# A change to a kernel

A Trainium2 kernel in raw Bass. Each change is traced through the code before it is run; then its result is given, and at the end why.

## The inputs

From the reference program:

~~~python
D_MODEL = 1024
BATCH = 1
SEQ = 512
DEPTH = 2
GRID_W = 64
CTX_LEN = 256
N_MIXERS = 2
N_FNET_LAYERS = (DEPTH + 1) // 2
N_RWKV_LAYERS = DEPTH // 2
N_VRES_LAYERS = N_RWKV_LAYERS - 1
FNET_GROUPS = 4
FNET_GROUP_DIM = D_MODEL // FNET_GROUPS
HEAD_SIZE = 64
N_HEADS = D_MODEL // HEAD_SIZE
D_DECAY_LORA = 64
D_AAA_LORA = 64
D_MV_LORA = 32
D_GATE_LORA = 128
N_DIRS = 2
N_EXPERTS = 16
D_EXPERT = 1024
CAPACITY_FACTOR = 2
NORM_EPS = 1e-6
LNX_EPS = 64e-5
HEAD_DIM = 64
N_GROUP_HEADS = 4
GROUP_WIDTH = N_GROUP_HEADS * HEAD_DIM
MIX_WIDTH = 4 * GROUP_WIDTH
MLA_Q_RANK = 256
MLA_KV_RANK = 128
MLA_NOPE = 64
MLA_ROPE = 32
MLA_V = 64
SWA_KV_HEADS = 2
SWA_WINDOW = 128
IDX_HEADS = 8
IDX_DIM = 32
DSA_TOPK = 256
FOX_HEADS = 4
D_FF = 4 * D_MODEL
ROPE_THETA = 10000.0
Q_BLOCK = 128
EPS = 1e-6
IN_WIDTH = sum(IN_SPLITS)
_drawn_inputs = setup_inputs
def setup_inputs(seed=0):
    out = dict(first_inputs(seed))
    for name, value in second_inputs(seed + 1).items():
        if name != "x":
            out[name + "_2"] = value
    return out
def setup_inputs(seed=0):
    import zlib
    import numpy as np
    out = dict(_drawn_inputs(seed))
    spreads = {}
    factors = {'ada_b': 3.033,
     'fnet_bo': 7.535,
     'rw_w1': 3.38,
     'rw_w2': 3.361,
     'rw_lnx_b': 8.0,
     'mla_q_norm_2': 8.0,
     'mla_kv_norm_2': 5.794,
     'swa_sinks_2': 8.0,
     'fox_b_f_2': 3.88}
    for name, (base, spread) in spreads.items():
        noise = np.random.default_rng([zlib.crc32(name.encode()), seed]).standard_normal(out[name].shape)
        drawn = base * np.exp(spread * noise) if base else spread * noise
        out[name] = __import__('jax').numpy.asarray(drawn.astype(out[name].dtype))
    for name, factor in factors.items():
        out[name] = (out[name] * factor).astype(out[name].dtype)
    return out
~~~

## The kernel

This version passes the check below. Parts that the changes do not touch are left out, as marked.

~~~python
import concourse.bass as bass
from concourse import mybir
from contextlib import ExitStack, contextmanager
import itertools
import math
import numpy as np
D = 1024
KT = D // 128
NX, NC = 512, 256
NE = 16
CAPX, CAPC = 2 * NX // NE, 2 * NC // NE
FILL = CAPX + CAPC
# ... lines 13 to 18 left out
CH, GC = 64, 4
NCH, NCX = (NX + NC) // CH, NX // CH
# ... lines 21 to 27 left out
for _name, _w in [("c", 16), ("ada_b", 96), ("norm_g", 32), ("fnet_bo", 8), ("final_g", 8), ("mix", 48),
                  ("rwp", 81), ("router", 256), ("layer2", 54), ("final2", 8)]:
# ... lines 30 to 34 left out
for _name, _w in [("ident", 128), ("ones", 128), ("headones", 128), ("iota_row", CAPX), ("rows", 6),
                  ("chunk", 780), ("level", 12 * CH), ("strict", 2 * CH), ("incl", 2 * CH),
                   ("eye2", CH)]:
# ... lines 38 to 42 left out
for _name, _w in [("cos64", 512), ("sin64", 512), ("cos32", 512), ("sin32", 512), ("rot64", 128), ("rot32", 128),
                  ("causal", 896), ("hide", 256), ("upto", 896)]:
# ... lines 45 to 47 left out
FN = {}
_n = 0
for _name, _w in [("C", 2 * 129), ("S", 2 * 128), ("cx", 2 * 257), ("cc", 129), ("sx", 2 * 255), ("sc", 127), ("alt", 386), ("w128", 1024)]:
# ... lines 51 to 59 left out
RK_PE, RK_DVE, RK_ACT, RK_POOL = [], [], [], []
LV_DVE, LV_ACT, LV_POOL = [], [], []
LEVELS, LOOPED = 6, 5
for _d in range(2):
# ... lines 64 to 100 stand in the diff
            RK_READ[_name][7] = [("dve", ("yf", _rest[0]))]
    elif _k == "kv":
        RK_READ[_name] = {(3, 0, 3)[_rest[1]]: [("dve", ("bc",) + _rest)]}
        if _rest[1]:
            RK_READ[_name][(None, 2, 4)[_rest[1]]] = [("dve", ("y",) + _rest)]
    elif _k in ("bc", "y"):
        RK_READ[_name] = {}
    elif _k == "sb":
        RK_READ[_name] = {_b: [("act", ("nt",) + _rest), ("act", ("ba",) + _rest)] for _b in (4, 5)}
    elif _k == "sk":
        RK_READ[_name] = {_b: [("dve", ("kt",) + _rest)] for _b in (0, 1)}
    elif _k == "L":
        _d, _l, _g = _rest
        RK_READ[_name] = {4 * _g + _b: [("lvd", ("T", _d, _l + 1, _g))] if _b < 2 else [("lva", ("HT", _d, _l + 1, _g))] for _b in range(4)}
    elif _k == "HT":
        RK_READ[_name] = {(2, 0)[_rest[2]] + _b: [("lvd", ("T", _rest[0], LEVELS, _rest[2]))] for _b in range(2)}
# ... lines 117 to 119 left out
        RK_READ[_name] = {RK_BANK[_k][_rest[-1] if _rest else 0]: [_by.get(_k, ("act", _name))]}
RK_FREE, _last = {}, {}
for _before in (1, 0):
    for _name in RK_PE:
        RK_FREE[_name] = {_b: [(_e, _s, _was - _before) for _e, _s in _steps] for _b in RK_READ[_name] if _b in _last
                          for _was, _steps in [_last[_b]]}
        for _b, _steps in RK_READ[_name].items():
# ... lines 127 to 165 left out
for _j, _name in enumerate(AT_PE):
    _k = _name[0]
    _b = {"L": _name[-1], "T": 4 + _name[-1] % 2 if _k == "T" else 0, "A": 6, "OT": 7}.get(_k, _j % 8)
# ... lines 169 to 171 left out
    if _name in (("uq", 2), ("uq", 3)):
# ... lines 173 to 181 left out
    def next(self, *name):
        at = place_in(self.order, name)
        n, self.last = at - self.last, at
        assert n > 0, name
        return n
# ... lines 187 to 197 left out
    def at(self, more=0):
        v = self.n + more
        for i, per in self.loops:
# ... lines 201 to 239 left out
        self.bank, self.width = 0, 8
# ... lines 241 to 244 left out
    def next(self, name):
        self.t[name].n += 1
        return self.t[name].at()
    def first_bank(self):
        self.bank = 0
# ... lines 250 to 265 left out
        for i, per in turn.loops:
# ... lines 267 to 269 left out
        at = self.slot()
# ... lines 271 to 286 left out
def build(nc, slabs_d, vecs_d, tabs1_d, tabs2_d, aux_d, lora_d, x_d, ctx_d, out_d, kv_d):
# ... lines 288 to 292 left out
    with stack:
# ... lines 294 to 306 left out
        PB = stack.enter_context(nc.psum_tensor("bank", [128, 8, 512], f32))
        P = [PB[:, i, :] for i in range(8)]
        slab_loaded = [sem(f"slab_loaded{s}") for s in range(2 * RING)]
        at_pe, at_dve, at_act, pe_steps = (sem(n) for n in ("at_pe", "at_dve", "at_act", "pe_steps"))
        rk_pe, rk_dve, rk_act, rk_pool = (sem(n) for n in ("rk_pe", "rk_dve", "rk_act", "rk_pool"))
# ... lines 312 to 324 left out
        class K:
            wrong = set()
            banks = P
# ... lines 328 to 347 left out
        rwp = vec("rwp").rearrange("p (q j) -> p q j", q=KT + 1)
# ... lines 349 to 399 left out
        index_float, gate = sb("index_float", [CAPX, 2])[:, :], sb("gate", [128, 1])[:, :]
# ... lines 401 to 430 left out
        ktile, o = cut(work, o, 768), o + 768
# ... lines 432 to 440 left out
        pp, o = cut(work, o, 10), o + 10
# ... lines 442 to 446 left out
        bd, o = cut(work, o, 768), o + 768
        kd, o = cut(work, o, 768), o + 768
        kn, o = cut(work, o, 768), o + 768
# ... lines 450 to 465 left out
        bonus, o = cut(work, o, 2, NX), o + 2 * NX
        assert o <= rw0 + 2 * KT * 768 + 3 * 768, o
        XT, TL = XX[:, 0, :, :], NL
        lw65, Lx65, Rev65 = (z.rearrange("p (c n) -> p c n", c=NCH) for z in (lw, Lx, Rev))
# ... lines 470 to 502 left out
        S, o = cut(work, o, HEADS, NX), o + HEADS * NX
# ... lines 504 to 508 left out
        of, rows_b = o2, {}
# ... lines 510 to 551 left out
        lows, sums, esink = ([cut(hcf, o + at + HEADS * j, HEADS) for j in range(2)] for at in (0, 8, 16))
        rstd2, final_inv, final_root = (PT[:, j, :] for j in range(3))
        OT = hx
# ... lines 555 to 557 left out
        TURN = {"cqi0": (Fm, 10, 32, None), "cqi1": (Fm, 11, 32, None), "cki": (Fm, 17, 32, None), "akr": (Fm, 16, 32, None),
# ... lines 559 to 592 left out
        def wide(what, half):
            if what == "r":
                return [(((2, 3, 0, 1), (6, 7, 2, 3))[half][m4], m4, NC, NX) for m4 in range(4)]
            return [(2 * m4 + q, m4, at, n) for m4 in range(4) for q, (at, n) in enumerate(((NC, NX), (0, NC)))]
        DECAY = -math.exp(-0.5)
        CHUNKED = "p (c n) -> p c n"
        def rk_done(engine, p, *name):
            order = {"pe": RK_PE, "dve": RK_DVE, "act": RK_ACT, "pool": RK_POOL}[engine]
            return {"pe": rk_pe, "dve": rk_dve, "act": rk_act, "pool": rk_pool}[engine], rk_count(order, p, name)
        def lv_done(engine, p, *name):
            order = {"lvd": LV_DVE, "lva": LV_ACT, "lvp": LV_POOL}[engine]
# ... lines 604 to 609 stand in the diff
        def factor_copies(name, kind):
            b, at = {"sb": 4, "sk": 0}[name], {"key": 128, "a": 384}[kind]
            return PB[:, b:b + 2, at:at + 128].rearrange("p x (c n) -> p x c n", c=2)
        PAIRED = "p (q i) n -> p q i n"
# ... lines 614 to 619 left out
        FIRST_PRE = (P[6], P[7]), (P[4], P[5])
# ... lines 621 to 623 left out
        def _(sp):
# ... lines 625 to 670 left out
            def load_keys(p):
                sp.dma_start(ktile, kv_d[0, p]).then_inc(k_loaded, 16)
# ... lines 673 to 691 left out
            with sp.Fori(0, KT) as p:
                sp.wait_ge(*rk_done("dve", p, "ksr"))
                load_keys(p + 1)
                sp.wait_ge(*rk_done("dve", p, "bonus"))
# ... lines 696 to 709 left out
        def _(pe):
# ... lines 711 to 812 left out
            def fn(name, a=None, n=None):
                lo, hi = FN[name]
# ... lines 815 to 874 left out
            def moe(l, ctx):
# ... lines 876 to 946 left out
                def experts(i, by_dma=False):
# ... lines 948 to 1048 left out
                    for half in range(2):
# ... lines 1050 to 1062 left out
                        if ctx:
                            ba, bb = bank(f"sc{half}a"), bank(f"sc{half}b")
# ... lines 1065 to 1122 left out
            def banks(p, *name, after=()):
                front, back = isinstance(p, int) and p < 0, isinstance(p, int) and p == KT
                freed = [(engine, before) + step for steps in RK_FREE[name].values() for engine, step, before in steps
                         if not (front and (step[0] in ("bonus", "res", "mv") or engine == "act" and step in RK_ACT[:RK_ACT.index(("pw", 0))])) and not (back and step[0] != "z")]
                for engine in ("dve", "act", "pool"):
                    order = {"dve": RK_DVE, "act": RK_ACT, "pool": RK_POOL}[engine]
                    last = max(((-step[1], place_in(order, step[2:])) for step in list(after) + freed if step[0] == engine), default=None)
                    if last:
                        pe.wait_ge(*rk_done(engine, p + last[0], *order[last[1] - 1]))
                for engine, order in (("lvd", LV_DVE), ("lva", LV_ACT), ("lvp", LV_POOL)):
                    last = max(((-step[1], place_in(order, step[2:])) for step in list(after) + freed if step[0] == engine), default=None)
                    if last and p + last[0] >= 0:
                        pe.wait_ge(*lv_done(engine, p + last[0], *order[last[1] - 1]))
                pe.sem_inc(pe_steps)
                return [P[b] for b in RK_READ[name]]
            def chunks(b):
                return range(GC * b, GC * b + GC)
            def turned_inverse(p, d, b, values=None):
# ... lines 1141 to 1143 left out
                for q, c in enumerate(chunks(b)):
                    m = turn2(out[:, q * CH:(q + 1) * CH], NT[d][:, c, :])
                    if values is not None:
                        mv = values_in(other, d, values, q)
                m.then_inc(rk_pe, rk.one("x0", d, b))
                if values is not None:
                    mv.then_inc(rk_pe, rk.one("mv", d, values))
            def turned_values(p):
                pe.wait_ge(v_loaded, p * 16 + 16)
                for h, cc in enumerate((range(0, 8), range(8, NCH))):
                    out, = banks(p, "vt", h)
# ... lines 1155 to 1167 stand in the diff
                at, n = ((0, NC), (NC, NX))[h]
                out, = banks(p, "kn", h, after=[("act", 0, "kq"), *[("act", 0, "pac", 0)] * (p < 0)])
                if p < 0:
                    out = FIRST_KEYS[h]
                mm(out[:, 0:n], headones, kn[:, at:at + n], 0, 1).then_inc(rk_pe, rk.next("kn", h))
            def head_sums(p, name, x, engine, step):
                out, = banks(p, name, after=[(engine, 0) + step])
                mm(out[:, :], headones, x, 0, 1).then_inc(rk_pe, rk.next(name))
            def gate_product(p):
                pe.wait_ge(g_loaded, p * 16 + 16)
                out, = banks(p, "gate", after=[("act", 0, "var")])
                mm(out[:, :], g2p, HG, 0, 1).then_inc(rk_pe, rk.next("gate"))
# ... lines 1180 to 1184 left out
            def last_values(p, d, b):
# ... lines 1186 to 1188 left out
                m.then_inc(rk_pe, rk.one("mv", d, b))
# ... lines 1190 to 1244 left out
            def inverse_times(p, d, b):
# ... lines 1246 to 1248 left out
                m.then_inc(rk_pe, rk.one("wu", d, b))
# ... lines 1250 to 1254 left out
            def chunk_products(p, d, b, beside=None):
# ... lines 1256 to 1266 left out
                m.then_inc(rk_pe, rk.one("ar", d, b))
                if beside is not None:
                    mo.then_inc(rk_pe, rk.one("kv", d, beside))
            def chunk_sums(p, d, b, beside=None):
                outs = [P[n] for n in RK_READ["kv", d, b]]
                pe.wait_ge(*rk_done("pe", p, "kv", d, b))
# ... lines 1273 to 1278 left out
                m.then_inc(rk_pe, rk.one("bc", d, b))
                if b:
# ... lines 1281 to 1285 left out
                    if beside is not None:
                        mo.then_inc(rk_pe, rk.one("kv", d, beside))
            for what, half in WIDE:
                pe.wait_ge(slab_loaded[me.slot()], me.landed())
                w = me.next_slab()
                if (what, half) == ("r", 1):
                    pe.wait_ge(*rk_done("act", -1, "pa", 0))
                for k in range(KT):
# ... lines 1294 to 1304 left out
                    if (what, half, k) == ("r", 0, 2):
                        pe.wait_ge(mix_drained, results)
                        lora_products(-1, 0)
                    if (what, half, k) == ("r", 0, 5):
                        key_sums(-1, 0)
                        key_sums(-1, 1)
                if what != "r":
                    pe.drain().then_inc(slab_used, 1)
# ... lines 1313 to 1326 stand in the diff
                    chain(p, a, next(steps))
                    turned_inverse(p, d, 1, 0)
                    chain(p, a, next(steps))
                    turned_inverse(p, d, 2, 1)
# ... lines 1331 to 1338 stand in the diff
                    last_level(p, d, 1)
                    chain(p, a, next(steps))
                    if d == 1:
                        head_sums(p, "var", sqs, "act", ("sq",))
# ... lines 1343 to 1353 left out
                    scores(p, a, 2)
                    if d == 0:
                        head_sums(p, "mean", Y, "dve", ("yf", 1))
                    else:
# ... lines 1358 to 1366 stand in the diff
            for j in range(1, NCH):
                chain(KT, 1, j)
                kept_warm(P[0], 1, 256)
            head_sums(KT, "mean", Y, "dve", ("yf", 1))
            kept_warm(P[0], 1)
            head_sums(KT, "var", sqs, "act", ("sq",))
# ... lines 1373 to 1406 left out
            with me.loop("layer", 2) as l:
# ... lines 1408 to 1466 left out
                def times_values(u, h):
# ... lines 1468 to 1471 left out
                    vt, vc = values(v, h)
# ... lines 1473 to 1649 left out
        def _(act):
# ... lines 1651 to 1661 left out
            def root(root, parts):
# ... lines 1663 to 1668 left out
                act.activation(root[:, 0:at], root[:, 0:at], ACT.Exp, scale=-0.5).then_inc(norm_act, me.add("na"))
# ... lines 1670 to 1685 left out
            for k in range(KT):
                act.activation(hx[:, k, 0:256], hx[:, k, 0:256], ACT.Identity, bias=mod[:, 0, 0, k, 0:1], scale=ghalf[:, k, 0:1])
                act.activation(hx[:, k, 257:512], hx[:, k, 257:512], ACT.Copy, scale=ghalf[:, k, 0:1]).then_inc(norm_act, me.add("na"))
# ... lines 1689 to 1773 left out
            for b, at, n, what in LORA:
                dst, func = {"w": (HW, ACT.Tanh), "a": (HA, ACT.Copy), "g": (HG, ACT.Sigmoid)}[what]
# ... lines 1776 to 1778 left out
            rk = Steps(RK_ACT)
            ONE = lambda z, n=GC: z.rearrange(CHUNKED, c=n)
            def copied(p, dst, src, *name, scale=1.0):
                act.wait_ge(*rk_done("pe", p, *({"nt": "sb", "ba": "sb"}.get(name[0], name[0]),) + name[1:]))
                act.activation(dst, src, ACT.Copy, scale=scale).then_inc(rk_act, rk.next(*name))
            def turned_values(p):
                copied(p, Vt[:, 0:8, :], ONE(rk_bank("vt", 0)[:, :], 8), "vt", 0)
# ... lines 1786 to 1803 stand in the diff
                act.activation(dst, bank, ACT.Ln, bias=bias, scale=scale).then_inc(rk_act, rk.next(*name))
            def key_logs(p):
                first, second = (rk_bank("kn", 0), rk_bank("kn", 1)) if p >= 0 else FIRST_KEYS
                logs(p, kn[:, 0:NC], first[:, 0:NC], eps[:, 0:1], 1.0, "kn", 0)
                logs(p, kn[:, NC:768], second[:, :], eps[:, 0:1], 1.0, "kn", 1)
            def key_roots(p):
                act.wait_ge(*rk_done("act", p, "kn", 1))
                act.activation(kn, kn, ACT.Exp, scale=-0.5).then_inc(rk_act, rk.next("kr"))
            def variance_logs(p):
                logs(p, sqs, rk_bank("var")[:, :], eps[:, 1:2], 1.0 / CH, "var")
            def variance_roots(p):
                act.wait_ge(*rk_done("act", p, "var"))
                act.activation(sqs, sqs, ACT.Exp, scale=-0.5).then_inc(rk_act, rk.next("rs"))
            def squares(p):
                act.wait_ge(*rk_done("dve", p, "cen"))
                act.activation(sqs, Yc, ACT.Square).then_inc(rk_act, rk.next("sq"))
            def affine(p):
                act.wait_ge(*rk_done("dve", p, "yn"))
                act.activation(Yc, Yc, ACT.Identity, bias=lnx[:, 1:2], scale=lnx[:, 0:1]).then_inc(rk_act, rk.next("aff"))
            def scanned(d):
                return (Lx65[:, :, 1:65], Lx65[:, :, 0:64]) if d == 0 else (Rev65[:, :, 0:64], Rev65[:, :, 1:65])
            def inverse_decays(p, d):
                act.wait_ge(*rk_done("dve", p, "scan", d))
                act.activation(E3.rearrange(CHUNKED, c=NCH), scanned(d)[0], ACT.Exp, scale=-DECAY).then_inc(rk_act, rk.next("e3", d))
            def earlier_decays(p, d):
                act.wait_ge(*rk_done("dve", p, "scan", d))
                act.activation(lw65[:, :, 1:65], scanned(d)[1], ACT.Exp, scale=DECAY).then_inc(rk_act, rk.next("elw", d))
            def own_decays(p, d):
                act.wait_ge(*rk_done("dve", p, "scan", d))
                act.activation(Ex.rearrange(CHUNKED, c=NCX), scanned(d)[0][:, GC:NCH, :], ACT.Exp, scale=DECAY)
                act.activation(ETa[d].unsqueeze(2), Lx65[:, :, 64:65], ACT.Exp, scale=DECAY).then_inc(rk_act, rk.next("exps", d))
# ... lines 1835 to 1840 left out
            def factors_turned(p, d, b):
                cs_ = slice(GC * b, GC * b + GC)
                act.wait_ge(*rk_done("pe", p, "sb", d, b))
                act.activation(BK[d][:, cs_, 0:CH].rearrange(PAIRED, i=2), factor_copies("sb", "key"), ACT.Copy, scale=-1.0)
                copied(p, AM[d][:, cs_, 0:CH].rearrange(PAIRED, i=2), factor_copies("sb", "a"), "ba", d, b)
            def inverse_copy(p, d, b):
                copied(p, WU[:, GC * b:GC * b + GC, :], ONE(rk_bank("wu", d, b)[:, :]), "wu", d, b, scale=0.5)
            def level_copies(p, d, l):
                for g in range(2):
                    act.wait_ge(*rk_done("pe", p, "L", d, l - 1, g))
                    act.activation(by_halves(NT[d], g), level_banks("HT", g), ACT.Copy).then_inc(lv_act, 1)
# ... lines 1852 to 1863 stand in the diff
                    own_decays(-1, 0)
                for b, m4, at, n in wide(what, half):
                    f = 4 * half + m4
                    dst = Rx[:, 1 + f, :] if what == "r" else {"k": Kst, "v": Vst}[what][:, f, at:at + n]
# ... lines 1868 to 1870 left out
                if what != "r" and half:
                    act.drain().then_inc(kv_staged, 1)
            act.wait_ge(v_loaded, 16)
            for b in range(3):
# ... lines 1875 to 1905 stand in the diff
                        variance_roots(p)
                    score_copy(p, a, 0)
                    factors_turned(p, a, 0)
                    inverse_copy(p, d, 0)
                    if d == 1:
                        affine(p)
                    inverse_copy(p, d, 1)
# ... lines 1913 to 1924 stand in the diff
            variance_roots(KT)
            affine(KT)
            tile_squares([(resx, sqx3)])
            root(rstd, [(P[7], NX)])
# ... lines 1929 to 1931 left out
            act.preload_act_table_set("natural_log_exp_and_others")
            def final_square(k):
                act.wait_ge(ex_drained, ex_dve(1, NE // 2 - 1, f"sx{k}"))
                act.activation(sq2[:, k, :], resx[:, k, :], ACT.Square).then_inc(final_squared, 1)
            def gained_square(k):
                act.activation(sq_gain[:, k, :], resx[:, k, :], ACT.Square, scale=vec("final_g")[:, k:k + 1]).then_inc(gain_squared, 1)
# ... lines 1938 to 1949 left out
            act.activation(final_root, final_inv, ACT.Exp, scale=-0.5).then_inc(norm_act, KT + 1)
            act.activation(final_inv, final_inv, ACT.Exp, scale=-1.0).then_inc(norm_act, KT)
            me.t["na"].n += 2 * KT + 1
            me.t["nd"].n += 2 * KT
            with me.loop("layer", 2) as l:
# ... lines 1955 to 1959 left out
                def copied(dst, src, *name, scale=1.0):
                    act.wait_ge(*at_done("pe", l, *name))
                    act.activation(dst, src, ACT.Copy, scale=scale).then_inc(at_act, ak.one(*name))
                def token_rows(dst, name, j, n):
                    copied(dst[:, 2 * j:2 * j + 2], at_bank(name, j)[:, 0:2 * n].rearrange("p (a n) -> p a n", a=2), name, j)
                def squared(name):
# ... lines 1966 to 1968 left out
                    act.activation(S[:, f, :], at_bank("x", name)[:, :], ACT.Square).then_inc(at_act, ak.one("x", name))
# ... lines 1970 to 2014 left out
                act.activation(S[:, 0:2, :], S[:, 0:2, :], ACT.Exp, scale=-0.5).then_inc(at_act, ak.one("root"))
# ... lines 2016 to 2070 left out
        def _(v):
# ... lines 2072 to 2084 left out
            def bc(x, *shape):
                return x.to_broadcast(list(shape))
# ... lines 2087 to 2173 left out
            def moe(l, ctx):
# ... lines 2175 to 2256 left out
                def experts(e, by_dma=False):
# ... lines 2258 to 2264 left out
                    if by_dma:
                        v.tensor_copy(gate, ex_bank(l, "putx")[:, 0:1]).then_inc(ex_drained, 1)
# ... lines 2267 to 2282 left out
                    for half in range(2):
# ... lines 2284 to 2287 left out
                        if by_dma:
                            v.tensor_scalar(ysx[:, at:at + 512], bx[:, :], gate, None, ALU.mult).then_inc(ex_drained, 1)
# ... lines 2290 to 2372 left out
            def parameters(p):
# ... lines 2374 to 2378 left out
                v.tensor_scalar(column(9), column(5), -1.0, 1.0, ALU.mult, ALU.add).then_inc(rk_dve, rk.next("pp"))
            def totals(p, d):
                v.wait_ge(*rk_done("act", p - 1 if d == 0 else p, "exps", d))
                v.tensor_copy(ETd[d], ETa[d]).then_inc(rk_dve, rk.one("et", d))
            def first_step(p, d, b):
                v.wait_ge(*rk_done("pe", p, "x0", d, b))
                v.tensor_tensor(TL[:, GC * b:GC * b + GC, :], rk_bank("x0", d, b)[:, 0:256].rearrange(CHUNKED, c=GC),
                                bc(levels[:, 1 - d, 0, :].unsqueeze(1), 128, GC, CH), ALU.mult).then_inc(lv_dve, 1)
            def step_of(p, d, l, g):
                v.wait_ge(*rk_done("pe", p, "L", d, l - 1, g))
                v.tensor_tensor(by_halves(TL, g), level_banks("H", g),
                                bc(levels[:, 1 - d, l, :].unsqueeze(1).unsqueeze(1), 128, 2, 3, CH), ALU.mult).then_inc(lv_dve, 1)
            def inverse(p, d, g):
                v.wait_ge(*rk_done("pe", p, "HT", d, LEVELS - 1, g))
                v.tensor_tensor(by_halves(XT, g), level_banks("last", g),
                                bc(eye2.unsqueeze(1).unsqueeze(1), 128, 2, 3, CH), ALU.add).then_inc(lv_dve, 1)
            def chain(p, d, j):
                v.wait_ge(*rk_done("pe", p, "z", d, j))
                if j < NCH - 1:
                    c = CHAIN[d][j]
                    v.scalar_tensor_tensor(Z[d], rk_bank("z", d, j)[:, 0:CH], ETd[d][:, c:c + 1], Bc[d][:, c, :], ALU.mult, ALU.add).then_inc(rk_dve, rk.next("z", d, j))
# ... lines 2400 to 2411 stand in the diff
            def decayed_sums(p, d):
                v.wait_ge(*rk_done("act", p, "elw", d))
                v.wait_ge(*rk_done("dve", p if d == 0 else p - 1, "kkn"))
                out, keys = arx[d][:, :, 0:4:3, :], kn[:, NC:768].rearrange("p (q i n) -> p q i n", i=2, n=CH)
                v.tensor_tensor(out, keys, lw65[:, GC:NCH, 1:65].rearrange(PAIRED, i=2), ALU.mult)
            def decayed_context(p, d):
                out, keys = arc[d][:, :, 0:3:2, :], kn[:, 0:NC].rearrange("p (q i n) -> p q i n", i=2, n=CH)
                v.tensor_tensor(out, keys, lw65[:, 0:GC, 1:65].rearrange(PAIRED, i=2), ALU.mult).then_inc(rk_dve, rk.next("ara", d))
# ... lines 2420 to 2423 left out
            def weighted_keys(p):
                v.wait_ge(*rk_done("pool", p, "ksm", 1))
                v.scalar_tensor_tensor(ksr, ksum, column(6), r_of(p + 1), ALU.mult, ALU.mult).then_inc(rk_dve, rk.one("ksr"))
            def masked_scores(p, d, b):
# ... lines 2428 to 2433 left out
                v.tensor_tensor(MT[d][:, cs_, :], p3[:, :, 0:CH], bc(tab("strict")[:, d * CH:(d + 1) * CH].unsqueeze(1), 128, GC, CH), ALU.mult).then_inc(rk_dve, rk.next("mt", d, b))
            def turned_keys(p, d, b):
                cs_ = slice(GC * b, GC * b + GC)
                v.wait_ge(*rk_done("pe", p, "sk", d, b))
                v.tensor_copy(BK[d][:, cs_, CH:128].rearrange(PAIRED, i=2), factor_copies("sk", "key")).then_inc(rk_dve, rk.next("kt", d, b))
            def centred(p):
                v.wait_ge(*rk_done("pe", p, "mean"))
                v.scalar_tensor_tensor(Yc, rk_bank("mean")[:, :], -1.0 / CH, Y, ALU.mult, ALU.add).then_inc(rk_dve, rk.next("cen"))
            def normed(p):
                v.wait_ge(*rk_done("act", p, "rs"))
                v.tensor_tensor(Yc, Yc, sqs, ALU.mult).then_inc(rk_dve, rk.next("yn"))
            def with_bonus(p):
                v.wait_ge(*rk_done("act", p, "aff"))
                v.tensor_tensor(Yc, Yc, bonus[:, (p - 1) % 2, :], ALU.add).then_inc(rk_dve, rk.next("res1"))
            def gated(p):
                v.wait_ge(*rk_done("pe", p, "gate"))
                v.wait_ge(*rk_done("dve", p, "res1"))
                v.tensor_tensor(r_of(p), Yc, rk_bank("gate")[:, :], ALU.mult).then_inc(rk_dve, rk.next("res"))
            def bonuses(p):
                v.wait_ge(*rk_done("pe", p, "bonus"))
                v.tensor_tensor(bonus[:, p % 2, :], rk_bank("bonus")[:, :], vtile[:, NC:768], ALU.mult).then_inc(rk_dve, rk.one("bonus"))
            def transitions(p, d, b):
                cs_, xb = slice(GC * b, GC * b + GC), slice(GC * b - GC, GC * b)
                v.wait_ge(*rk_done("pe", p, "ar", d, b))
# ... lines 2458 to 2461 left out
                v.tensor_tensor(At[d][:, cs_, :], p3[:, :, 0:CH], bc(eye2.unsqueeze(1), 128, GC, CH), ALU.add).then_inc(rk_dve, rk.one("ar", d, b))
            def additions(p, d, b):
                cs_ = slice(GC * b, GC * b + GC)
                v.wait_ge(*rk_done("pe", p, "bc", d, b))
                p3 = rk_bank("kv", d, b)[:, 0:256].rearrange(CHUNKED, c=GC)
                v.tensor_tensor(Bc[d][:, cs_, :], p3, bc(ETd[d][:, cs_].unsqueeze(2), 128, GC, CH), ALU.mult).then_inc(rk_dve, rk.one("bc", d, b))
                if b:
# ... lines 2469 to 2471 left out
                    if d == 0:
                        v.tensor_copy(y, p2).then_inc(rk_dve, rk.one("y", d, b))
                    else:
                        v.tensor_tensor(y, y, p2, ALU.add).then_inc(rk_dve, rk.one("y", d, b))
            def first_state(p, d):
                v.wait_ge(*rk_done("dve", p, "bc", d, 2))
                v.tensor_copy(Z[d], Bc[d][:, CHAIN[d][0], :]).then_inc(rk_dve, rk.one("zi", d))
# ... lines 2479 to 2506 left out
            for z in (Y, Yc, bonus[:, 0, :], bonus[:, 1, :]):
# ... lines 2508 to 2512 left out
            v.drain().then_inc(rk_dve, rk.rest())
            for p in range(KT):
                for d in range(2):
                    a = 1 - d
# ... lines 2517 to 2539 stand in the diff
                        chain(p, a, next(steps))
                    if d == 0:
                        weighted_keys(p)
# ... lines 2543 to 2560 left out
                    else:
                        with_bonus(p)
                        v.tensor_copy(lnx, lnxn).then_inc(rk_dve, rk.one("lnx"))
# ... lines 2564 to 2578 left out
            v.wait_ge(*rk_done("pool", KT - 1, "dec", 0, 2))
# ... lines 2580 to 2592 left out
            def pair_added(sq, squared, k):
                v.wait_ge(squared, k + 2)
                v.tensor_tensor(sq[:, k, :], sq[:, k, :], sq[:, k + 1, :], ALU.add).then_inc(final_added, 1)
# ... lines 2596 to 2606 left out
            with me.loop("layer", 2) as l:
                ak = Steps(AT_DVE)
                def taken(name, step):
                    dst, j, d, scale = TURN[name]
# ... lines 2611 to 2617 left out
                def joined(name):
                    dst, j, d, scale = TURN[name]
# ... lines 2620 to 2649 left out
                def rows_out(u):
# ... lines 2651 to 2657 left out
                    v.tensor_tensor(rowsO.rearrange("p (h n) -> p h n", h=HEADS), at_bank("A", u)[:, 0:256].rearrange("p (h n) -> p h n", h=HEADS),
                                    bc(sums[u % 2].unsqueeze(2), 128, HEADS, 64), ALU.mult).then_inc(at_dve, ak.one("ev", u))
# ... lines 2660 to 2681 left out
                v.scalar_tensor_tensor(lf, lf, 0.0, le, ALU.min, ALU.subtract).then_inc(at_dve, ak.one("lf", 2))
# ... lines 2683 to 2751 left out
                v.tensor_tensor(h_t["t3"], hx[:, 4:8, 256:512], hx[:, 0:4, 256:512], ALU.subtract).then_inc(ff_turned, 1)
                v.drain()
                v.tensor_tensor(h_t["t1"], hx[:, 0:4, 256:512], hx[:, 0:4, 0:256], ALU.subtract).then_inc(ff_turned, 1)
                v.drain()
                v.tensor_tensor(h_t["t2"], hx[:, 4:8, 256:512], h_t["t1"], ALU.subtract).then_inc(ff_turned, 1)
                v.drain()
                v.tensor_tensor(h_t["t4"], h_t["t2"], hx[:, 4:8, 0:256], ALU.subtract).then_inc(ff_turned, 1)
# ... lines 2759 to 2803 left out
        def _(pool):
# ... lines 2805 to 2821 left out
            for half in range(2):
# ... lines 2823 to 2825 left out
                pool.tensor_tensor(wsum[1][:, 4 * half:4 * half + 4, :], w[:, 0:4, :], w[:, 4:8, :], ALU.subtract).then_inc(norm_pool, 1)
# ... lines 2827 to 2900 left out
                pool.tensor_tensor(kd[:, cs_], kd[:, cs_], E3[:, cs_], ALU.mult).then_inc(rk_pool, rk.next("dec", d, b))
# ... lines 2902 to 2928 left out
            with me.loop("layer", 2) as l:
# ... lines 2930 to 2958 left out
                for c in range(2):
# ... lines 2960 to 2966 left out
                    for j in range(4):
# ... lines 2968 to 2970 left out
                        parts = down_weights(w)
# ... lines 2972 to 2985 left out
def shape_tables():
# ... lines 2987 to 3028 left out
    def put(name, a, w):
        lo = FN[name][0]
        for j, at in enumerate(range(0, a.shape[0], 128)):
# ... lines 3032 to 3037 left out
    for name, T, at in (("x", 512, 0), ("c", 256, 257)):
# ... lines 3039 to 3045 left out
def lay_out(i):
# ... lines 3047 to 3106 left out
    kv = np.concatenate([np.arange(128 * h, 128 * h + 64) for h in range(4)] + [np.arange(128 * h + 64, 128 * h + 128) for h in range(4)])
# ... lines 3108 to 3127 left out
    parts = {
# ... lines 3129 to 3131 left out
        "rwp": np.concatenate([np.stack([tiles(z) for z in (g["rw_w0"][0, 0], g["rw_w0"][0, 1], g["rw_a0"][0, 0], g["rw_a0"][0, 1], g["rw_kk"][0],
                                            g["rw_ka"][0], g["rw_rk"][0].reshape(-1), g["rw_lnx_w"][0], g["rw_lnx_b"][0])], 2).reshape(128, 72), np.zeros((128, 9), f)], 1),
# ... lines 3134 to 3142 left out
def kernel(**inputs):
# ... lines 3144 to 3151 left out
    kv = nc.dram_tensor("kv", (2, KT + 1, 128, 768), _mybir.dt.float32, kind="Internal").ap()
# ... lines 3153 to 3155 left out
~~~

## The check

Each version is built for the chip and then run in the instruction-level simulator with its race detector on. The run must end, and the outputs must be finite and agree with the reference within bounds. A version can fail by a data race, a semaphore race, a deadlock, NaN or inf, wrong values, a read of memory that it has not written, or a refusal by the build. The simulator fills memory that was never written with NaN and refuses most reads of bytes that still belong to an earlier tile. The race detector takes semaphore waits and drains, with what follows from them, as order. Queue order serves between TensorE's matmuls and transposes, except in the row-tile case below; on another engine it does not order a compute instruction's write after an earlier compute instruction's read, whatever the distance. It also counts as data races, when nothing orders them, two engines on one PSUM bank and 32-partition quadrant, reads included; two matmuls from different row tiles of one tiling mode into one bank and quadrant; and two Pool instructions in which different Q7 cores both read or both write the same 16 partitions, the cores being counted from each operand's start partition. A wait on an engine's compute instruction covers its earlier compute instructions. Most reads of SBUF or PSUM bytes last written under another tensor's name are refused, padding included.

## Change 1, to the kernel above

~~~diff
--- before.py
+++ after.py
@@ -64,37 +64,38 @@
     _a = 1 - _d
     _zs = iter([("z", _a, _j) for _j in range(1, NCH)])
     _z = lambda n=1: [next(_zs) for _ in range(n)]
-    RK_PE += [("pre", _a, 0), ("pre", _a, 1)] + ([("vt", 0), ("vt", 1)] if _d == 0 else [])
+    RK_PE += [("vt", 0), ("vt", 1)] if _d == 0 else []
     RK_PE += [("x0", _d, 0)] + _z() + [("x0", _d, 1), ("mv", _d, 0)] + _z()
-    RK_PE += [("x0", _d, 2), ("mv", _d, 1), ("mv", _d, 2)] + [("bonus",), ("kn", 0), ("kn", 1)] * _d
+    RK_PE += [("x0", _d, 2), ("mv", _d, 1), ("mv", _d, 2)] + [("bonus",)] * _d
     RK_PE += [("L", _d, _l, _g) for _l in range(LOOPED) for _g in range(2)]
     RK_PE += [("HT", _d, LOOPED, 0)] + _z() + [("HT", _d, LOOPED, 1)] + _z() + [("var",)] * _d
     RK_PE += _z() + [("sb", _a, 0), ("sk", _a, 0)] + _z() + [("wu", _d, 0)] + _z() + [("wu", _d, 1)] + _z()
     RK_PE += _z() + [("sb", _a, 1), ("sk", _a, 1)] + _z() + [("wu", _d, 2)] + _z()
     RK_PE += [("ar", _d, 0), ("kv", _d, 0), ("sb", _a, 2), ("sk", _a, 2)] + [("gate",) if _d else ("mean",)] + [("bc", _d, 0), ("ar", _d, 1), ("kv", _d, 1)]
-    RK_PE += [("bc", _d, 1), ("y", _d, 1), ("kv", _d, 2), ("ar", _d, 2), ("bc", _d, 2), ("y", _d, 2)]
+    RK_PE += [("pre", _d, 0), ("bc", _d, 1), ("y", _d, 1), ("kv", _d, 2), ("ar", _d, 2), ("pre", _d, 1), ("bc", _d, 2), ("y", _d, 2)]
+    RK_PE += [("kn", 0), ("kn", 1)] * _a
     _zs = iter([("z", _a, _j) for _j in range(1, NCH - 1)])
-    RK_DVE += [("pp",)] * _d + [("et", _d)] + _z(2) + [("scan", _a)] + [("bonus",), ("kkn",)] * _d + [("ara", _a)]
+    RK_DVE += [("pp",)] * _d + [("et", _d)] + [("scan", 0)] * _d + _z(2) + [("scan", 1)] * _a + [("kkn",), ("bonus",)] * _d + [("ara", _a)]
     RK_DVE += _z(2) + [("ksr",)] * _a + _z() + [("mt", _a, 0)] + _z() + [("kt", _a, 0)] + _z() + [("yn",)] * _d + _z(2)
     RK_DVE += [("mt", _a, 1)] + _z() + [("kt", _a, 1), ("yf", _a), ("ar", _d, 0), ("mt", _a, 2), ("kt", _a, 2)] + ([("res1",), ("lnx",)] if _d else [("cen",)])
     RK_DVE += [("bc", _d, 0), ("ar", _d, 1), ("bc", _d, 1), ("y", _d, 1)] + [("res",)] * _d + [("ar", _d, 2), ("bc", _d, 2), ("y", _d, 2), ("zi", _d)]
-    RK_ACT += [("pw", _a), ("pa", _a), ("pwc", _a), ("pac", _a)] + ([("kq",)] if _d else [("vt", 0), ("vt", 1)]) + [("mv", _d, _b) for _b in range(3)]
-    RK_ACT += [("kn", 0), ("kn", 1)] * _d + [("ka", _a)] + [("kr",)] * _d + [("elw", _a), ("e3", _a), ("exps", _a)] + [("var",), ("rs",)] * _d
+    RK_ACT += [] if _d else [("vt", 0), ("vt", 1)]
+    RK_ACT += [("mv", _d, _b) for _b in range(3)] + [("ka", _a), ("elw", _a), ("e3", _a), ("exps", _a)] + [("var",), ("rs",)] * _d
     RK_ACT += [("nt", _a, 0), ("ba", _a, 0), ("wu", _d, 0)] + [("aff",)] * _d + [("wu", _d, 1), ("nt", _a, 1), ("ba", _a, 1), ("wu", _d, 2)]
-    RK_ACT += [("nt", _a, 2), ("ba", _a, 2)] + [("sq",)] * _a
+    RK_ACT += [("kq",)] * _a + [("nt", _a, 2), ("ba", _a, 2)] + [("sq",)] * _a
+    RK_ACT += [("pw", _d), ("pa", _d), ("pwc", _d), ("pac", _d)] + [("kn", 0), ("kn", 1), ("kr",)] * _a
     RK_POOL += [("qm", _d, 1), ("qm", _d, 2), ("kdk", _a), ("bdk", _a), ("dec", _a, 0), ("ksm", _a), ("dec", _a, 1), ("dec", _a, 2)]
     LV_DVE += [("T", _d, 0, _b) for _b in range(3)] + [("T", _d, _l, _g) for _l in range(1, LEVELS + 1) for _g in range(2)]
     LV_ACT += [("HT", _d, _l, _g) for _l in range(1, LEVELS) for _g in range(2)]
     LV_POOL += [("ni", _d, _b) for _b in range(3)]
 LV_FIRST = 2
-RK_BANK = {"vt": (0, 1), "x0": (2, 0, 2), "mv": (1, 0, 1), "kn": (3, 4), "var": (3,), "gate": (7,), "bonus": (5,),
-           "mean": (7,), "wu": (2, 3, 2), "ar": (6, 6, 5)}
+RK_BANK = {"vt": (2, 7), "x0": (1, 3, 1), "mv": (0, 4, 5), "kn": (2, 7), "var": (3,), "gate": (7,), "bonus": (7,),
+           "mean": (7,), "wu": (2, 3, 2), "ar": (6, 6, 6)}
 RK_READ = {}
 for _name in RK_PE:
     _k, _rest = _name[0], _name[1:]
     if _k == "pre":
-        RK_READ[_name] = {(4, 7)[_rest[1]]: [("act", (("pw", "pwc")[_rest[1]], _rest[0]))],
-                          (5, 3)[_rest[1]]: [("act", (("pa", "pac")[_rest[1]], _rest[0]))]}
+        RK_READ[_name] = {0: [("act", ("pac", _rest[0]))]} if _rest[1] else {1: [("act", ("pw", _rest[0]))], 5: [("act", ("pa", _rest[0]))]}
     elif _k == "z":
         RK_READ[_name] = {6: [("dve", _name)]} if _rest[1] < 11 else {}
         if _rest[1] == GC:
@@ -604,6 +605,12 @@
             return {"lvd": lv_dve, "lva": lv_act, "lvp": lv_pool}[engine], lv_count(order, p, name)
         def rk_bank(*name):
             return P[list(RK_READ[name])[0]]
+        def lora_banks(p, d, h):
+            if p < 0 and d == 0:
+                return FIRST_PRE[h]
+            if h:
+                return P[0][:, 0:256], P[0][:, 256:512]
+            return P[1], P[5]
         def score_banks(name):
             b = {"sb": 4, "sk": 0}[name]
             return PB[:, b:b + 2, :].rearrange("p x n -> p (x n)")
@@ -1155,13 +1162,13 @@
                     for q, c in enumerate(cc):
                         m = turn2(out[:, q * CH:(q + 1) * CH], vtile[:, c * CH:(c + 1) * CH], across=True)
                     m.then_inc(rk_pe, rk.one("vt", h))
-            def lora_products(p, d):
+            def lora_products(p, d, parts=(0, 1)):
                 if d == 0:
                     pe.wait_ge(k_loaded, p * 32 + 64)
-                for h, (at, n) in enumerate(((NC, NX), (0, NC))):
-                    outw, outa = banks(p, "pre", d, h)
-                    if p < 0:
-                        outw, outa = FIRST_PRE[h]
+                for h in parts:
+                    at, n = ((NC, NX), (0, NC))[h]
+                    banks(p, "pre", d, h)
+                    outw, outa = lora_banks(p, d, h)
                     pe.matmul(outw[:, 0:n], wa2[two[d], 0:128], HW[two[d], at:at + n], start=True, stop=True)
                     pe.matmul(outa[:, 0:n], wa2[two[1 - d], 128:256], HA[two[1 - d], at:at + n], start=True, stop=True).then_inc(rk_pe, rk.next("pre", d, h))
             def key_sums(p, h):
@@ -1313,14 +1320,14 @@
             pe.wait_ge(mix_drained, results - 4)
             for b in range(3):
                 scores(-1, 0, b)
+            lora_products(-1, 1)
             pe.drain().then_inc(rk_pe, rk.rest())
-            pe.wait_ge(*rk_done("act", -1, *RK_ACT[-1]))
+            pe.wait_ge(*rk_done("act", -1, "ba", 0, 2))
             pe.wait_ge(*rk_done("dve", -1, *RK_DVE[-1]))
             for p in range(KT):
                 for d in range(2):
                     a = 1 - d
                     steps = iter(range(1, NCH))
-                    lora_products(p, a)
                     if d == 0:
                         turned_values(p)
                     turned_inverse(p, d, 0)
@@ -1331,8 +1338,6 @@
                     last_values(p, d, 2)
                     if d == 1:
                         head_sums(p, "bonus", ksr, "dve", ("ksr",))
-                        key_sums(p, 0)
-                        key_sums(p, 1)
                     looped_levels(p, d)
                     last_level(p, d, 0)
                     chain(p, a, next(steps))
@@ -1358,9 +1363,14 @@
                         gate_product(p)
                     chunk_sums(p, d, 0)
                     chunk_products(p, d, 1, beside=1)
+                    lora_products(p, d, (0,))
                     chunk_sums(p, d, 1, beside=2)
                     chunk_products(p, d, 2)
+                    lora_products(p, d, (1,))
                     chunk_sums(p, d, 2)
+                    if d == 0:
+                        key_sums(p, 0)
+                        key_sums(p, 1)
                 assert rk.rest() == 0
             pe.wait_ge(*rk_done("dve", KT - 1, *RK_DVE[-1]))
             pe.wait_ge(*rk_done("act", KT - 1, *RK_ACT[-1]))
@@ -1786,18 +1796,16 @@
                 copied(p, Vt[:, 8:NCH, :], ONE(rk_bank("vt", 1)[:, 0:256]), "vt", 1)
             def squared_keys(p):
                 act.wait_ge(k_loaded, p * 32 + 64)
-                act.wait_ge(*rk_done("dve", p, "pp"))
-                act.activation(kn, ktile, ACT.Square, scale=pp[:, 4:5]).then_inc(rk_act, rk.next("kq"))
+                act.activation(kn, ktile, ACT.Square, scale=rwp[:, p + 1, 4:5]).then_inc(rk_act, rk.next("kq"))
             def sigmoids(p, d):
-                act.wait_ge(*(rk_done("dve", p, "pp") if d == 0 else rk_done("pool", p - 1, "dec", 0, 2)))
                 for h, (names, lo, hi) in enumerate(((("pw", "pa"), GC, NCH), (("pwc", "pac"), 0, GC))):
                     n = (hi - lo) * CH
                     act.wait_ge(*rk_done("pe", p, "pre", d, h))
-                    bw, ba = (P[b] for b in RK_READ["pre", d, h]) if p >= 0 else FIRST_PRE[h]
-                    act.activation(lw65[:, lo:hi, 1:65], bw[:, 0:n].rearrange(CHUNKED, c=hi - lo), ACT.Sigmoid, bias=pp[:, d:d + 1]).then_inc(rk_act, rk.next(names[0], d))
-                    act.activation(bd[:, lo * CH:hi * CH], ba[:, 0:n], ACT.Sigmoid, bias=pp[:, 2 + d:3 + d]).then_inc(rk_act, rk.next(names[1], d))
+                    bw, ba = lora_banks(p, d, h)
+                    act.activation(lw65[:, lo:hi, 1:65], bw[:, 0:n].rearrange(CHUNKED, c=hi - lo), ACT.Sigmoid, bias=rwp[:, p + 1, d:d + 1]).then_inc(rk_act, rk.next(names[0], d))
+                    act.activation(bd[:, lo * CH:hi * CH], ba[:, 0:n], ACT.Sigmoid, bias=rwp[:, p + 1, 2 + d:3 + d]).then_inc(rk_act, rk.next(names[1], d))
             def key_factors(p, d):
-                act.wait_ge(*rk_done("act", p, "pac", d))
+                act.wait_ge(*rk_done("act", p if d == 0 else p - 1, "pac", d))
                 act.activation(kd, bd, ACT.Identity, bias=pp[:, 9:10], scale=pp[:, 5:6]).then_inc(rk_act, rk.next("ka", d))
             def logs(p, dst, bank, bias, scale, *name):
                 act.wait_ge(*rk_done("pe", p, *name))
@@ -1852,12 +1860,12 @@
             act.drain().then_inc(lv_act, LV_FIRST)
             for what, half in WIDE:
                 if (what, half) == ("r", 0):
+                    squared_keys(-1)
                     sigmoids(-1, 0)
-                    squared_keys(-1)
                     act.preload_act_table_set("natural_log_exp_and_others")
                     key_logs(-1)
+                    key_roots(-1)
                     key_factors(-1, 0)
-                    key_roots(-1)
                 if (what, half) == ("r", 1):
                     earlier_decays(-1, 0)
                     inverse_decays(-1, 0)
@@ -1875,31 +1883,25 @@
                 score_copy(-1, 0, b)
                 factors_turned(-1, 0, b)
             act.preload_act_table_set("sigmoid_and_others")
+            sigmoids(-1, 1)
+            act.preload_act_table_set("natural_log_exp_and_others")
             assert rk.rest() == 0
             for p in range(KT):
                 for d in range(2):
                     a = 1 - d
-                    sigmoids(p, a)
                     if d == 0:
                         turned_values(p)
-                    else:
-                        squared_keys(p)
                     for b in range(3):
                         copied(p, AM[d][:, GC * b:GC * b + GC, CH:128], ONE(rk_bank("mv", d, b)[:, 0:256]), "mv", d, b)
-                    act.preload_act_table_set("natural_log_exp_and_others")
-                    if d == 1:
-                        key_logs(p)
                     for l in range(1, LEVELS):
                         level_copies(p, d, l)
                         if l == 1:
                             key_factors(p, a)
-                        elif l == 2 and d == 1:
-                            key_roots(p)
-                        elif l == 2 + d:
+                        elif l == 2:
                             earlier_decays(p, a)
-                        elif l == 3 + d:
+                        elif l == 3:
                             inverse_decays(p, a)
-                        elif l == 4 + d:
+                        elif l == 4:
                             own_decays(p, a)
                     if d == 1:
                         variance_logs(p)
@@ -1913,12 +1915,18 @@
                     score_copy(p, a, 1)
                     factors_turned(p, a, 1)
                     inverse_copy(p, d, 2)
+                    if d == 0:
+                        squared_keys(p)
+                    act.preload_act_table_set("sigmoid_and_others")
                     score_copy(p, a, 2)
                     factors_turned(p, a, 2)
                     if d == 0:
                         squares(p)
-                    if p < KT - 1 or d == 0:
-                        act.preload_act_table_set("sigmoid_and_others")
+                    sigmoids(p, d)
+                    act.preload_act_table_set("natural_log_exp_and_others")
+                    if d == 0:
+                        key_logs(p)
+                        key_roots(p)
                 assert rk.rest() == 0
             squares(KT)
             variance_logs(KT)
@@ -2400,12 +2408,13 @@
                 else:
                     v.tensor_tensor(Y, Y, P[7][:, :], ALU.add).then_inc(rk_dve, rk.next("yf", d))
             def scan(p, d):
-                v.wait_ge(*rk_done("act", p, "pac", d))
+                v.wait_ge(*rk_done("act", p if d == 0 else p - 1, "pac", d))
                 m = v.tensor_tensor_scan(Lx, tab("chunk"), lw, 0.0, ALU.mult, ALU.add)
-                if d == 1:
-                    v.drain()
-                    m = v.tensor_tensor(Rev65, bc(Lx65[:, :, 64:65], 128, NCH, 65), Lx65, ALU.subtract)
-                m.then_inc(rk_dve, rk.next("scan", d))
+                if d == 0:
+                    m.then_inc(rk_dve, rk.next("scan", d))
+            def remaining_sums():
+                v.drain()
+                v.tensor_tensor(Rev65, bc(Lx65[:, :, 64:65], 128, NCH, 65), Lx65, ALU.subtract).then_inc(rk_dve, rk.next("scan", 1))
             def normed_keys(p):
                 v.wait_ge(*rk_done("act", p, "kr"))
                 v.scalar_tensor_tensor(kn, ktile, column(4), kn, ALU.mult, ALU.mult).then_inc(rk_dve, rk.next("kkn"))
@@ -2517,23 +2526,25 @@
                     if d == 1:
                         parameters(p)
                     totals(p, d)
+                    scan(p, a)
                     steps = iter(range(1, NCH))
                     first_step(p, d, 0)
                     chain(p, a, next(steps))
                     first_step(p, d, 1)
                     chain(p, a, next(steps))
+                    if d == 1:
+                        normed_keys(p)
                     first_step(p, d, 2)
-                    scan(p, a)
-                    if d == 1:
+                    if d == 0:
+                        remaining_sums()
+                    else:
                         bonuses(p)
                     for l in range(1, LEVELS):
                         step_of(p, d, l, 0)
                         step_of(p, d, l, 1)
-                        if l == 2 and d == 1:
-                            normed_keys(p)
-                        elif l == 3 + d:
+                        if l == 3:
                             decayed_sums(p, a)
-                        elif l == 4 + d:
+                        elif l == 4:
                             decayed_context(p, a)
                     for g in range(2):
                         inverse(p, d, g)
~~~

### Trace

1. The hunks in order.
 - Order lists: `pre` moves to the tail of each (p,d) and `kn` to the tail of d=0. `scan`, `kkn`, `kq`, `kr` and `pw..pac` move in RK_DVE and RK_ACT. RK_BANK changes vt, x0, mv, kn, bonus and ar. `pre` now reads banks 1 and 5, then bank 0 alone.
 - `lora_banks`: new. `lora_products` gains `parts`.
 - PE: `lora_products(-1, 1)` joins the preamble, the wait on RK_ACT[-1] becomes `ba,0,2`, and `key_sums` moves.
 - ACT: `squared_keys` and `sigmoids` read `rwp[:, p + 1, ...]`. The waits on `pp` and on Pool `dec` go. `key_factors` waits on p-1 for d=1. Both loops are reordered.
 - DVE: `scan` moves to the start of (p,d), `remaining_sums` is split off, and `normed_keys` and the decays move.

2. Do the step orders match the code, given `assert n > 0`?
 - PE tail: `chunk_sums(0)` gives bc0, `chunk_products(1, beside=1)` gives ar1 and kv1, then pre0, then bc1, y1, kv2, then ar2, pre1, bc2, y2, and kn for d=0. The list reads the same.
 - ACT, d=0: vt, mv, ka, elw, e3, exps, nt0, ba0, wu0, wu1, nt1, ba1, wu2, kq, nt2, ba2, sq, pw..pac, kn, kr. The code does the same.
 - ACT, d=1: mv, ka, elw, e3, exps, var, rs, ..., ba2, pw..pac.
 - ACT preamble: kq, pw0..pac0, kn, kr, ka0, elw0, e3, exps, nt/ba 0, pw1..pac1, so `rest()==0`.
 - DVE, d=1: pp, et, scan0, z, z, kkn, bonus. DVE, d=0: et, z, z, scan1. Both match.

3. Does `pre` part 1 in one bank destroy data? `P[0][:, 0:256]` and `P[0][:, 256:512]` each take one matmul with start and stop. By the Trainium skill's PSUM page a start clears bits over the bank and not data, and neither half accumulates further. Both results stand. The registered reader is `pac`, which is later on ACT than `pwc`, so freeing bank 0 covers both.

4. Who used those banks before?
 - pre0, bank 1: the last reader is `kt,a,2`. Bank 5: `nt/ba,a,2`. `ar,2` moved to bank 6, so it does not meet bank 5.
 - pre1, bank 0: kv1 is read by DVE `bc,d,1`, and PE issued bc1 before pre1. `banks` derives these waits from RK_FREE, with no circular demand.
 - The next x0,0 takes bank 1 after `pw` and mv,0 takes bank 0 after `pac`, both of the previous half.
 - bonus in bank 7 follows kn,1 there (freed by ACT `kn,1`). The L levels then wait for DVE `bonus`, and z,GC opens bank 7 later.
 - vt,1 in bank 7 precedes z,GC and the levels. vt,0 in bank 2 follows y,1,1.

 Every pair has a reader in RK_READ.

5. The preamble with p=-1.
 - `lora_products(-1, 1)` writes P[1], P[5], P[0]. pre,1,0 waits for kt,0,2 and ba,0,2; both really occur at -1, and `ba,0,2` lies after `pw,0`, so the `front` filter keeps it.
 - pre,1,1 waits for DVE `bc,1,1` of -1. That count comes only from `v.drain().then_inc(rk_dve, rk.rest())`. PE already waited for RK_DVE[-1] a few lines later, so DVE does not depend on what follows there.
 - ACT then does `sigmoids(-1, 1)` on those products. No cycle.

6. Is `pp` read unordered in `key_factors`, now that no ACT line waits on `pp`?
 - Main loop: `key_factors(p, 0)` follows `level_copies(p, 1, 1)`, which waits for PE L. That depends on DVE `first_step`, issued after `parameters(p)`; a wait on an engine's compute instruction covers its earlier compute instructions.
 - At -1: PE `pre,0,0` waits for DVE `kt,1,2` of -1. In RK_DVE that step lies in the d=0 half, before `pp`, so its count is first reached by the preamble's jump to `pp` or a later step. ACT waits for `pre`, which carries the order on. Those preamble lines are left out; the list order makes it so if `parameters` opens the -1 work.
 - `rwp` is 9x9, so p+1 runs 0..8 in bounds.

7. Do `sigmoids(p, d)` overwrite live `bd` or `lw`?
 - The removed wait was on Pool `dec`. Now `pe pre,d,h` comes after `sb,a,2` and `sk,a,2` on PE, whose `scores` operands come from Pool `dec` and DVE `ara`; the wait lines of `scores` are left out. With that wait, the readers of bd and lw65 are finished.
 - At the next half, `scan` waits for pac: (p,0) asks p-1's pac,1 and (p,1) asks p's pac,0. At p=0 that is `sigmoids(-1, 1)`.

8. Does the early `scan` overwrite Lx while ACT reads it? At (p,d) the previous scan had direction d. `totals(p, d)` stands right before `scan(p, a)` and waits for `exps,d`, of p-1 for d=0 and of p for d=1; `own_decays` is ACT's last reader, after elw and e3. That closes it. `remaining_sums` drains first, then reads Lx, and its increment is what ACT waits on.

9. `squared_keys(p)` in (p,0) overwrites kn. Earlier readers are DVE `ara,1` and Pool `bdk,1`. ACT has passed `sb,1,1`, which needs both through its operands. The new ktile comes by `k_loaded` p*32+64 after `ksr(p)`: 64 at p=0, 288 at p=7. ksr comes early in d=0, so DVE does not need ACT's later steps there. `load_keys(p + 1)` stands before the `bonus` wait on SP, so the count does not hang on d=1. The other k_loaded increment is in lines left out.

10. Weights: `lora_products(p, 1)` reads `wa2` for block p+1. The next `load_keys` waits for `ksr(p+1)`, which DVE issues after `scan(p+1, 1)` has waited for pac,1, hence after PE pre,1. The reload cannot overtake the read.

11. `normed_keys(p)` waits for kr of p, made at the end of (p,0) on ACT. Its PE source kn waits for kq, y and cen of d=0 only. DVE in (p,1) stalls on it but supplies nothing it needs.

12. Loop end: `sigmoids(KT-1, 1)` now writes bd and lw late. PE waits for RK_ACT[-1], now pac,1, before `chain(KT, ...)`, and DVE's chain follows PE. The tables are right: the sigmoid set before `sigmoids`, `natural_log_exp_and_others` after it and before `variance_logs(KT)`. Other users of the region after the loop are in lines left out.

13. Weighing: no printed line fails. The riskiest new access is `sigmoids(p, d)` writing bd and lw65 without the Pool wait, closed by the wait on `pre,d,h` behind `sb,a,2`. The remaining risk is a left-out wait, in `parameters` or `scores`, that names a moved step. The forecast is a pass.

Verdict before the run: it passes the check (chance of passing: 77 in 100).

### Result

The version failed with a data race.

~~~text
PsumBankConflict: PSUM bank conflict (core 0): PE WRITE(bank) and the earlier PE WRITE(bank) both use PSUM bank 0, partitions 0-31, and nothing orders them: the earlier instruction is PE instruction #4316 and engine PE is only synchronized with PE instructions through #4313. PSUM collision: two Tensor Engine matmuls from different row tiles (stationary operands at SBUF partitions 64 and 0, tiling mode 64x128) write the same PSUM bank quadrant (partitions 0-127 and 0-127) without ordering. The PE array runs different row tiles of one tiling mode concurrently; on trn2 this is NRT error 1004 (PSUM_COLLISION) at 4 or more fp32 columns per matmul and silently wrong sums at 1-2 columns.
Prior Instruction I-3117 :  PE Matmult out=[dt.float32@bank_set:[[4096, 128], [1, 256]]] in=[dt.float32@work_set+1626624:[[25344, 64], [1, 256]], dt.float32@work_set+1644800:[[25344, 64], [1, 128]]] start_tensor_calc=True stop_tensor_calc=True tile_size=(64, 128) tile_position=(64, 0) 
Current Instruction I-3118 :  PE Matmult out=[dt.float32@bank_set+256:[[4096, 128], [1, 256]]] in=[dt.float32@work_set+5376:[[25344, 64], [1, 256]], dt.float32@work_set+22912:[[25344, 64], [1, 128]]] start_tensor_calc=True stop_tensor_calc=True tile_size=(64, 128) tile_position=(0, 0)  update:S[rk_pe]+=5
~~~

## Trying a fix

Both instructions are the matmuls of `lora_products(-1, 1)`, part 1. The earlier takes `two[1]` (partition 64) into `P[0][:, 0:256]`; the current takes `two[0]` (partition 0) into `P[0][:, 256:512]`. The current one's `+=5` is the list distance from `pre,1,0` to `pre,1,1`: bc, y, kv, ar, pre. The change set this off by giving part 1 of `lora_banks` one bank where two had served. Disjoint columns do not help: different row tiles run concurrently, and queue order does not separate them. The main loop repeats the pair in both directions. A repair must complete the first matmul before the second starts. A drain between them does so and keeps the bank plan; another bank would alter `RK_FREE` waits and could meet the undrained preamble results. Part 0 uses two banks.

~~~diff
--- before.py
+++ after.py
@@ -1171,4 +1171,6 @@
                     outw, outa = lora_banks(p, d, h)
                     pe.matmul(outw[:, 0:n], wa2[two[d], 0:128], HW[two[d], at:at + n], start=True, stop=True)
+                    if h:
+                        pe.drain()
                     pe.matmul(outa[:, 0:n], wa2[two[1 - d], 128:256], HA[two[1 - d], at:at + n], start=True, stop=True).then_inc(rk_pe, rk.next("pre", d, h))
             def key_sums(p, h):
~~~

The drain orders the two row tiles in bank 0 for every call of part 1, and changes no semaphore count, bank or space. It waits only for earlier PE work, so it adds no cycle. The next user of bank 0 already waits for `pac`. The main risk is a second fault: the run stopped in the preamble, so the reordered main loop, with its left-out waits in `scores` and Pool, is still untested. Chance of passing: 71 in 100.

The patched version passed the check.

The run confirms that ordering the pair inside `lora_products` suffices, and it raised nothing in the reordered main loop; the patched version was not run on a chip. The patch cures the fault and keeps the change's banks. It gives up any overlap of the two part 1 matmuls, also in `lora_products(-1, 0)`, where `FIRST_PRE` has two banks. The try said that a repair must complete the first matmul before the second starts; separate banks for the pair would also have met the rule. The definition of `two` is left out, but the message gives the partitions 64 and 0. What the try says of the undrained preamble results rests on left-out lines.

## Why change 1 failed

Deciding rule: queue order serves between TensorE's matmuls and transposes, except between two matmuls from different row tiles of one tiling mode into one PSUM bank and quadrant. The check's text states it, and the Trainium skill's PSUM page agrees. Before the change, each `pre` step had two banks, in the main loop 4 and 5 or 7 and 3, so the pair never met in one. A chip would be harmed: that page measured error 1004 for such pairs at 4 or more fp32 columns.

The trace in hindsight. Step 3 went wrong. It tested whether one `start` clears the other's data, and never asked what orders the two matmuls, which share an engine but not a row tile. The operands `wa2[two[d], 0:128]` and `wa2[two[1 - d], 128:256]`, printed in the diff, take opposite indices, and `D_DECAY_LORA = 64` with `D_AAA_LORA = 64` points to 64-partition halves, hence likely different row tiles. The check's text names that case outright.

Step 4 traced who used the banks before, and never the pair inside one call. Step 13 therefore ranked the SBUF accesses as riskiest, and its "no printed line fails" was false: the two `pe.matmul` lines with the printed `lora_banks` fail. The patched version passed with those SBUF accesses unchanged.

Step 6 holds at -1 only on the condition it states, since the preamble's DVE lines are left out.

To carry over. When a change puts the outputs of two matmuls into one PSUM bank and 32-partition quadrant, compare the start partitions of their stationary operands: different row tiles of one tiling mode need separate banks or quadrants, or a drain or wait between them, even when the columns are disjoint.
